# A gated block mixing RWKV-style recurrence, local attention and spatial gating

A Trainium2 kernel in Tile, and a series of changes to it. Each change is traced through the code, then its result is given.

The kernel projects a modulated input in column units of 512, with each fp32 operand split into a high and a low F32R part. Seven generator streams (recurrence chains, solves, preparation, attention, spatial gating, early output weights, and projections with the output product) are interleaved by `drive`. While the code is traced, `Model` simulates the engines: it places tensor-engine operations at once, in program order, and lets `step` choose an order for DVE, ACT, POOL and SP. `finish()` pins these orders with `NOSYNC` edges, while Tile derives the semaphores and gives out the slots of each tag. The outputs of the branches go through the DRAM tiles `ydr` to a final product with `wout`, a scaled residual and a layer norm over sixteen row tiles.

## The inputs

The reference program's inputs, by name, type and shape:

~~~text
x: float32 [1, 2048, 1024]
c: float32 [1, 1024]
w_ada: float32 [1, 1024, 3072]
b_ada: float32 [1, 3072]
w_in: float32 [1, 1024, 3968]
sgu_ln_g: float32 [1, 256]
sgu_ln_b: float32 [1, 256]
w_spatial: float32 [1, 4, 128, 128]
b_spatial: float32 [1, 4, 128]
mu_shift: float32 [1, 1280]
w_decay0: float32 [1, 384]
w_decay2: float32 [1, 64, 384]
a0: float32 [1, 384]
a2: float32 [1, 64, 384]
k_k: float32 [1, 384]
k_a: float32 [1, 384]
r_k: float32 [1, 6, 64]
lnx_g: float32 [1, 384]
lnx_b: float32 [1, 384]
v0: float32 [0, 384]
v1: float32 [0, 384, 32]
v2: float32 [0, 32, 384]
rel_bias: float32 [1, 6, 513]
w_out: float32 [1, 1024, 1024]
ln_g: float32 [1, 1024]
ln_b: float32 [1, 1024]
~~~

## The kernel

This version passes the check below. Parts that the changes do not touch are left out, as marked.

~~~python
import math
from contextlib import ExitStack
import concourse.bass as bass
import concourse.tile as tile
from concourse import mybir
from concourse._compat import with_exitstack
F32 = mybir.dt.float32
F32R = mybir.dt.float32r
AF = mybir.ActivationFunctionType
ALU = mybir.AluOpType
AX = mybir.AxisListType
T = 2048
D = 1024
KT = 8
U = 512
NU = T // U
HALF = 2
C = 64
NOSYNC = mybir.DependencyInfo(mybir.DependencyClass.NoSync, mybir.DependencyReason.DATA)
NC8 = U // C
NKEY = 640
SYNC = mybir.DependencyInfo(mybir.DependencyClass.Sync, mybir.DependencyReason.DATA)
ON_PE = (1,)
LJ = 5
ON_POOL = (3, 5, 7, 9, 11, 13, 15)
AHEAD = [1, 2, 3, 5, 6, 7, 7, 7]
NEW = [2, 2, 2, 1, 0, 0, 0, 0]
EHALF = 0.6065306597126334 / 2
ALPHA = 2.0 ** 0.25
G_U, G_V, G_G = 0, 2, 4
G_R, G_K, G_VB, G_LO, G_GB = 6, 9, 12, 15, 16
G_Q, G_KC, G_VC, G_GC = 19, 22, 25, 28
P_C, P_BADA, P_MULO = 0, 8, 32
P_PAIR, N_PAIR = 33, 10
P_SGU = P_PAIR + 3 * N_PAIR
NPV = P_SGU + 4
K_ID, K_CENT, K_ONES, K_MASK, K_B2, K_WM, K_T0 = 0, 128, 256, 384, 512, 514, 642
NCST = 514
class Op:
    __slots__ = ("eng", "ins", "dur", "lat", "deps", "prio", "seq", "start", "end", "port", "nbytes", "first", "same")
class Model:
    SEM = 0.045
    def __init__(self, tc):
        self.tc = tc
        self.free = dict(PE=0.0, DVE=0.0, ACT=0.0, POOL=0.0, SP=0.0)
        self.port = [0.0, 0.0]
        self.dma = 0.0
        self.pending = {e: [] for e in ("DVE", "ACT", "POOL", "SP")}
        self.order = {e: [] for e in self.pending}
        self.tiles, self.slots, self.byname = {}, {}, {}
        self.prio, self.seq = 0, 0
        self.mode, self.last_mm = None, None
    def alloc(self, ap, tag, bufs):
        s = self.slots.setdefault(tag, [])
        name = ap.tensor.name
        self.tiles[name] = [[], s[-bufs] if len(s) >= bufs else None, s[-1] if s else None, None]
        s.append(name)
    def slot_done(self, tag, bufs):
        s = self.slots.get(tag, [])
        return len(s) < bufs or all(self.done(o) for o, _, _ in self.tiles[s[-bufs]][0])
    def done(self, o):
        return o.end is not None and o.end + o.lat <= self.now + 1e-9
    @property
    def now(self):
        return self.free["PE"]
    @staticmethod
    def box(ap):
        sh = tuple(ap.tensor.shape)
        dims = [(abs(int(s)), int(n)) for s, n in ap.ap]
        off = int(ap.offset)
        if "DRam" in type(ap.tensor).__name__ or not dims:
            return 0, 1, off, off + sum(s * (n - 1) for s, n in dims) + 1
        row = math.prod(sh[1:])
        f = off % row
        return off // row, off // row + dims[0][1], f, f + sum(s * (n - 1) for s, n in dims[1:]) + 1
    def access(self, op, ap, write):
        name = ap.tensor.name
        t = self.tiles.setdefault(name, [[], None, None, None])
        if t[1] is not None:
            for o, _, _ in self.tiles[t[1]][0]:
                (op.same if o.eng == op.eng != "SP" else op.deps).append(o)
            t[1] = None
        if t[3] is None:
            t[3] = op
            if t[2] and self.tiles[t[2]][3] is not op and self.tiles[t[2]][3]:
                op.first.append(self.tiles[t[2]][3])
        elif t[3] is not op:
            op.first.append(t[3])
        b = self.box(ap)
        for o, w, c in t[0]:
            if (w or write) and o is not op:
                if o.eng == op.eng != "SP":
                    op.same.append(o)
                elif b[0] < c[1] and c[0] < b[1] and b[2] < c[3] and c[2] < b[3]:
                    op.deps.append(o)
        t[0].append((op, write, b))
        if len(t[0]) > 60:
            t[0][:] = [x for x in t[0] if x[1] or not self.done(x[0])]
    def add(self, eng, kind, ins, extra=()):
        op = Op()
        op.eng, op.ins, op.prio, op.seq, op.start, op.end, op.port, op.nbytes = eng, ins, self.prio, self.seq, None, None, False, 0
        self.seq += 1
        op.deps, op.first, op.same, op.lat = list(extra), [], [], self.SEM
        aps = lambda z: [x.bass_ap for x in z if hasattr(x, "bass_ap")]
        ins_, outs = aps(ins.ins), aps(ins.outs)
        for a in ins_:
            self.access(op, a, False)
        for a in outs:
            self.access(op, a, True)
        self.byname[ins.name] = op
        size = lambda a: math.prod([int(n) for _, n in a.ap][1:]) if len(a.ap) > 1 else 1
        n = max([size(a) for a in outs + ins_] or [1])
        psum = lambda a: str(a.space).upper().find(bass.MemoryType.PSUM) >= 0
        ps = any(psum(a) for a in ins_ + outs)
        wide = [a for a in ins_ if size(a) > 1 and not psum(a)]
        cols = [a for a in ins_ if size(a) == 1]
        u = 0.0
        if eng == "DVE":
            if kind in ("tensor_copy", "tensor_scalar"):
                fast = not ps and n > 1
                u, op.port = 0.15 + n * (0.00052 if fast else 0.00104), fast
            elif kind == "tensor_tensor_scan":
                u, op.port = 0.15 + n * 0.0021, False
            elif kind == "memset":
                u = 0.09 + n * 0.0005
            else:
                u = 0.15 + n * 0.00104 + (0.06 if kind == "scalar_tensor_tensor" and cols else 0.0)
                u += 0.08 if kind == "tensor_tensor_reduce" else 0.0
                op.port = len(wide) > 1 or (len(wide) == 1 and len(cols) > 0 and not ps)
        elif eng == "ACT":
            u = 0.18 + n * 0.00083 + 0.1 * len(cols) + (0.19 if len(outs) > 1 else 0.0)
        elif eng == "POOL":
            if kind == "memset":
                u = 0.1 + n * 0.00083
            elif kind == "pow":
                u, op.port = 0.4 + 0.155 * n, True
            elif kind == "tensor_scalar":
                u, op.port = 0.1 + n * 0.00093, True
            else:
                u, op.port = 0.19 + n * 0.00215, True
        elif eng == "SP":
            u = 0.06
            op.nbytes = 4 * math.prod([int(c) for _, c in outs[0].ap])
        op.dur = u
        if eng == "PE":
            self.pe(op, kind, ins_, outs)
        else:
            self.pending[eng].append(op)
        return op
    def pe(self, op, kind, ins_, outs):
        while any(d.end is None for d in op.deps + op.first + op.same):
            assert self.step(1e9), "the tensor engine waits for ever"
        t = max([self.free["PE"]] + [d.end + d.lat for d in op.deps])
        n = math.prod([int(c) for _, c in outs[0].ap][1:])
        k = max(int(a.ap[0][1]) for a in ins_)
        m = int(outs[0].ap[0][1])
        up = lambda z: 32 if z <= 32 else 64 if z <= 64 else 128
        mode = up(k), up(m)
        if kind == "transpose":
            c = max(0.00085 * n, 0.05)
        elif any(a.dtype == F32R for a in ins_):
            c = max(n * 0.000417 + 0.017, 0.112)
        elif mode == (128, 128):
            c = 2 * max(n * 0.00083, 0.112)
        else:
            c = max(2 * (0.00083 * n + 0.00083 * m) / ((128 // mode[0]) * (128 // mode[1]) if 32 not in mode else 4), 0.048)
            if mode == (64, 64):
                c *= 2
        if mode != self.mode:
            t += 0.095
        self.mode = mode
        op.start, op.end, op.lat = t, t + c, 0.21
        self.free["PE"] = t + c
    def step(self, t):
        best = None
        for e, p in self.pending.items():
            c = None
            for o in p:
                if any(d.end is None for d in o.deps) or any(d.end is None for d in o.first) or any(d.end is None for d in o.same):
                    continue
                r = max([0.0] + [d.end + d.lat for d in o.deps] + [d.start for d in o.first])
                r = max(r, self.free[e])
                late = r - (0.25 if o.prio >= 5 else 0.0)
                k = (max(late, self.free[e]), -o.prio, o.seq)
                if c is None or k < c[0]:
                    c = k, r, o
            if c and (best is None or c[1] < best[0]):
                best = c[1], c[2]
        if best is None or best[0] > t:
            return False
        s, o = best
        self.pending[o.eng].remove(o)
        if o.port:
            i = 0 if o.eng == "DVE" else 1
            s = max(s, self.port[1 - i])
            self.port[i] = s + o.dur
        o.start = s
        self.free[o.eng] = s + o.dur
        if o.eng == "SP":
            self.dma = max(self.dma, s + 1.4) + o.nbytes / 290e3
            o.end = self.dma + 0.3
        else:
            o.end = s + o.dur
        o.deps = o.first = o.same = ()
        self.order[o.eng].append(o)
        return True
    def advance(self):
        while self.step(self.now):
            pass
    def wait(self, dt=0.05):
        self.free["PE"] += dt
        self.advance()
    def finish(self):
        while self.step(1e9):
            pass
        for e, ops in self.order.items():
            for a, b in zip(ops, ops[1:]):
                self.tc.add_manual_dep(b.ins, a.ins.name, NOSYNC, reason="order of the engine")
class Engine:
    def __init__(self, model, eng, name):
        self.m, self.e, self.n = model, eng, name
    def __getattr__(self, kind):
        f = getattr(self.e, kind)
        def call(*a, **k):
            r = f(*a, **k)
            self.m.add(self.n, "pow" if ALU.pow in a else kind, r.ins)
            return r
        return call
@with_exitstack
def kernel_body(
    ctx: ExitStack, tc: tile.TileContext,
    x: bass.AP, xt: bass.AP, wada: bass.AP, win: bass.AP, wout: bass.AP, pv: bass.AP,
    cst: bass.AP, lora: bass.AP, wst: bass.AP, bsb: bass.AP, btab: bass.AP,
    lng: bass.AP, lnb: bass.AP, out: bass.AP,
):
    nc = tc.nc
    md = Model(tc)
    PE, V, A, G, SP = (Engine(md, e, n) for e, n in ((nc.tensor, "PE"), (nc.vector, "DVE"), (nc.scalar, "ACT"), (nc.gpsimd, "POOL"), (nc.sync, "SP")))
    pool = ctx.enter_context(tc.tile_pool(name="sb", bufs=1))
    psum = ctx.enter_context(tc.tile_pool(name="ps", bufs=1, space=bass.MemoryType.PSUM))
    dram = ctx.enter_context(tc.tile_pool(name="dr", bufs=1, space=bass.MemoryType.DRAM))
    cnt = [0]
    def sb(shape, tag, bufs=1, dt=F32):
        cnt[0] += 1
        t = pool.tile(shape, dt, tag=tag, bufs=bufs, name=f"{tag}_{cnt[0]}")
        md.alloc(t, tag, bufs)
        return t
    def dr(shape, tag, bufs=1):
        cnt[0] += 1
        t = dram.tile(shape, F32, tag=tag, bufs=bufs, name=f"{tag}_{cnt[0]}")
        md.alloc(t, tag, bufs)
        return t
    BANKS = dict(pj=2, at=1, rwp=1, rc=1, sc=1)
    def ps(tag, shape=(128, 512)):
        cnt[0] += 1
        t = psum.tile(list(shape), F32, tag=tag, bufs=BANKS[tag], name=f"{tag}_{cnt[0]}")
        md.alloc(t, "ps_" + tag, BANKS[tag])
        return t
    def pj():
        return ps("pj")
    def at():
        return ps("at")
    def rwp():
        return ps("rwp")
    last_pe = [None]
    last_v = [None]
    def in_order(ins):
        if last_pe[0] is not None:
            tc.add_manual_dep(ins, last_pe[0], NOSYNC, reason="order of the tensor engine")
        last_pe[0] = ins.name
    def mm(o, l, r, start=True, stop=True):
        i = PE.matmul(o, l, r, start=start, stop=stop)
        in_order(i.ins)
        return i.ins
    def tr(o, i, idn):
        in_order(PE.transpose(o, i, idn).ins)
    def R(*aps, banks=()):
        names = [a.tensor.name for a in aps]
        return lambda: (all(md.done(o) for n in names for o, w, _ in md.tiles[n][0] if w)
                        and all(md.slot_done("ps_" + b, BANKS[b]) for b in banks))
# ... lines 281 to 299 left out
    def mod_acc(w, tag="macc", bufs=2):
        acc = sb([128, 128], tag, bufs=bufs)
        V.tensor_scalar(acc, w[0], sc[:, 0:1], None, ALU.mult)
        for k in range(1, KT):
            V.scalar_tensor_tensor(acc, w[k], sc[:, k:k + 1], acc, ALU.mult, ALU.add)
        return acc
    def mod_acc_pool(w, tag, bufs):
        acc = sb([128, 128], tag, bufs=bufs)
        a, b = w
        for n, z in enumerate(w):
            G.tensor_tensor(z, z, sc[:, 4 * n:4 * n + 4].unsqueeze(2).to_broadcast([128, 4, 128]), ALU.mult)
        G.tensor_tensor(a, a, b, ALU.add)
        G.tensor_tensor(a[:, 0:2], a[:, 0:2], a[:, 2:4], ALU.add)
        G.tensor_tensor(acc, a[:, 0], a[:, 1], ALU.add)
        return acc
    def mod_col(pm, acc=None, w=None):
        if w:
            for k in range(KT):
                mm(pm, w[k], sc[:, k:k + 1], k == 0, k == KT - 1)
        else:
            mm(pm, acc, ones1)
# ... lines 321 to 350 left out
    vcar = [dr([128, U], f"vcar{p}") for p in range(3)]
    ydr = [[dr([128, U], f"y{m}_{u}") for u in range(NU)] for m in range(KT)]
    done = set()
    held, let_go = {}, set()
    def room(tag, bufs):
        h = held.setdefault(tag, [])
        return len(h) < bufs or h[-bufs] in let_go
    def take(tag, key):
        held.setdefault(tag, []).append(key)
    def free(*keys):
        let_go.update(keys)
    def until(*keys):
        while not all(k in done for k in keys):
            yield None
    def next_h(u):
        h = ([], [])
        def step(k):
            h_tile(k, u, h)
            if k == KT - 1:
                hcur[:] = [h]
        return step
    hcur = []
    kept = {}
    def keep(g, hi, lo):
        kept[g] = dr([128, 2, KT, 128], f"win{g}")
        for n, parts in enumerate((hi, lo)):
            m = KT // len(parts)
            for i, z in enumerate(parts):
                SP.dma_start(kept[g][:, n, i * m:(i + 1) * m], z.bitcast(F32))
    def raw_w(g):
        wr = sb([128, KT, 128], "wr", bufs=2)
        SP.dma_start(wr, win[g])
        return wr
    def split_w(g, wr):
        wl = sb([128, KT, 128], "wl", bufs=2, dt=F32R)
        wh = sb([128, KT, 128], "wh", bufs=2, dt=F32R)
        if g in kept:
            SP.dma_start(wh.bitcast(F32), kept[g][:, 0])
            SP.dma_start(wl.bitcast(F32), kept[g][:, 1])
            return wh, wl
        G.tensor_scalar(wh, wr, 1.0, 1.0, ALU.mult, ALU.mult)
        G.tensor_tensor(wl, wr, wh.bitcast(F32), ALU.subtract)
        keep(g, [wh], [wl])
        return wh, wl
    def proj(evac, key, tag, bufs, then, wh, wl):
        while not room(tag, bufs):
            yield None
        take(tag, key)
        hh, hl = hcur[0]
        yield R(wh, wl, hh[0], hl[0], banks=("pj",))
        pt = pj()
        for k in range(KT):
            if k:
                yield R(hh[k], hl[k])
            mm(pt, wh[:, k, :], hh[k], k == 0, False)
            mm(pt, wh[:, k, :], hl[k], False, False)
            mm(pt, wl[:, k, :], hh[k], False, k == KT - 1)
            if then:
                then(k)
        got[key] = evac(pt)
        if accs and R(*[acc for _, acc in accs], banks=("pj",))():
            pm = pj()
            for n, (b, acc) in enumerate(accs):
                mod_col(pm[:, n:n + 1], acc)
            b = accs[0][0]
            V.tensor_tensor(mod[:, b:b + len(accs)], pm[:, 0:len(accs)], mod[:, b:b + len(accs)], ALU.add)
            accs.clear()
        done.add(key)
        yield True
    got = {}
    def need(*keys):
        yield from until(*keys)
        yield R(*[got[k] for k in keys])
    def mixer(slot, mucol, tag, bufs):
        def ev(pt):
            m = pvt[:, mucol:mucol + 1]
            o = sb([128, U], tag, bufs=bufs)
            A.activation(o, pt, AF.Copy, scale=omu[:, mucol - P_MULO:mucol - P_MULO + 1])
            V.scalar_tensor_tensor(o[:, 1:U], pt[:, 0:U - 1], m, o[:, 1:U], ALU.mult, ALU.add)
            V.scalar_tensor_tensor(o[:, 0:1], lastc[:, slot:slot + 1], m, o[:, 0:1], ALU.mult, ALU.add)
            V.tensor_copy(lastc[:, slot:slot + 1], pt[:, U - 1:U])
            return o
        return ev
    def gater(tag, bufs):
        def ev(pt):
            o = sb([128, U], tag, bufs=bufs)
            A.activation(o, pt, AF.Tanh, scale=0.5)
            V.scalar_tensor_tensor(o, o, 1.0, pt, ALU.add, ALU.mult)
            return o
        return ev
    def copier(tag, bufs, scale=1.0):
        def ev(pt):
            o = sb([128, U], tag, bufs=bufs)
            A.activation(o, pt, AF.Copy, scale=scale)
            return o
        return ev
    def widen(cols, tag, bufs=1):
        big = sb([128, 4, 2, 64], tag, bufs=bufs)
        V.tensor_copy(big, cols.rearrange("p (i h) -> p i h", h=2).unsqueeze(3).to_broadcast([128, 4, 2, 64]))
        return big
    def spread(big, pt):
        for i in range(4):
            tr(pt[:, i * 128:(i + 1) * 128], big[:, i].rearrange("p h d -> p (h d)"), ident)
        return pt
    def store_y(m, u, o):
        SP.dma_start(ydr[m][u], o)
        done.add(("y", m, u))
    HS = [slice(0, 64), slice(64, 128)]
    OS = [slice(64, 128), slice(0, 64)]
# ... lines 460 to 621 left out
    def rwkv_chain(s):
# ... lines 623 to 629 left out
        sq = sb([128, U], "pq")
        def outputs(c0, pr1):
            cols = lambda c: slice(256 + (c - c0) * C, 256 + (c - c0 + 1) * C)
            for c in range(c0, c0 + 4):
                for h in range(2):
                    mm(pr1[HS[h], cols(c)], sv[:, h, c, :], lr[:, c, 1, h, :], c == c0, False)
            for c in range(c0, c0 + 4):
                for h in range(2):
                    q = HS[h]
                    mm(pr1[q, cols(c)], sav[q, h, c, :], gb[q, c, 1, :], False, c == c0 + 3)
            cs = slice(c0 * C, (c0 + 4) * C)
            A.activation(yg[:, cs], pr1[:, 256:512], AF.Copy, scale=pvt[:, b + 8:b + 9])
            A.activation(sq[:, cs], pr1[:, 256:512], AF.Square)
# ... lines 643 to 688 left out
    def rsq(o, src, mul, eps):
        V.tensor_scalar(o, src, mul, eps, ALU.mult, ALU.add)
        G.tensor_tensor(o, o, half_m[:, 0:o.shape[1]], ALU.pow)
    def attn_unit(p, u):
# ... lines 693 to 714 left out
        def blocks(i):
            b = [(kp, j) for j in range(i, 4)] if u > 0 else []
            return b + [((k, vt), j) for j in range(0, i + 1)]
        def scores(i):
# ... lines 719 to 738 left out
            assert sorted(order) == sorted(a0 + a1)
            def products(todo):
                for h, c0, n, m in todo:
                    qq = slice(64 * h, 64 * h + 64)
                    src, j = bl[n]
                    ins = mm(s[:, c0:c0 + m * 128], q[qq, i * 128:(i + 1) * 128], src[0][qq, j * 128:(j + m) * 128])
                return ins
# ... lines 746 to 751 left out
            def rest():
                if common:
                    tc.add_manual_dep(products(order[-1:]), first, SYNC, reason="one bank, two row tiles")
# ... lines 755 to 766 left out
        def both(i, s):
            pe1 = softmax(i, 1, s)
            return [softmax(i, 0, s), pe1]
# ... lines 770 to 816 left out
    def sgu_unit(j, u):
        keys = [(n, j, u) for n in ("av", "au", "ag")]
        yield from need(*keys)
        v, uu_t, gs = (got[n] for n in keys)
        yield R(v, banks=("at",))
# ... lines 822 to 845 left out
        free(*keys)
    unit = {}
    accs = []
    def gate_cols(b0):
        for b in (b0, b0 + 1):
            w = sb([128, KT, 128], "wr", bufs=2)
            SP.dma_start(w, wada[b])
            accs.append((b, mod_acc([w[:, k, :] for k in range(KT)])))
    def lo_ev(pt):
        lo = mixer(0, P_MULO, "lo", 2)(pt)
        A.activation(lo[0:64], lo[0:64], AF.Tanh)
        return lo
    later = []
    def load_later(o, i):
        d = SP.dma_start(o, i)
        if later:
            tc.add_manual_dep(d.ins, later[0], SYNC, reason="behind the modulation")
            md.byname[d.ins.name].deps.append(md.byname[later[0]])
    def begin():
        b = P_PAIR
        first = [(G_LO, lo_ev, ("lo", 0), "lo"),
                 (G_K, mixer(2, b + 1, "bk_in", 2), ("k", 0, 0), "bk_in"),
                 (G_R, mixer(1, b, "br_in", 2), ("r", 0, 0), "br_in"),
                 (G_VB, mixer(3, b + 2, "bv_in", 2), ("v", 0, 0), "bv_in"),
                 (G_KC, copier("ck_in", 3), ("ck", 0, 0), "ck_in"),
                 (G_VC, copier("cv_in", 2), ("cv", 0, 0), "cv_in"),
                 (G_Q, copier("cq_in", 2, 0.125), ("cq", 0, 0), "cq_in")]
        pts = [pj(), pj(), rwp()]
        sc3 = ps("sc", (128, 1536))
        pts += [sc3[:, n * 512:(n + 1) * 512] for n in range(3)] + [ps("rc")]
        pm = at()
        def whole(tag, bufs=1, dt=F32, parts=1):
            t = sb([128, parts * KT, 128], tag, bufs=bufs, dt=dt)
            return [[t[:, p * KT:(p + 1) * KT]] for p in range(parts)]
        def halves(*tags):
            return [sb([128, 4, 128], t, bufs=n, dt=dt) for t, n, dt in tags]
        def split(t, m):
            n = m // len(t)
            return [z[:, i * (KT // m):(i + 1) * (KT // m)] for z in t for i in range(n)]
        def rows(t):
            return [z[:, 0] for z in split(t, KT)]
        def load(t, src):
            m = KT // len(t)
            for n, z in enumerate(t):
                SP.dma_start(z, src[:, n * m:(n + 1) * m])
        homes = [whole("wh", 2, F32R) + whole("wl", 2, F32R) for _ in range(2)]
        homes += [whole("lr", 2, F32R, 2) for _ in range(2)]
        homes += [whole(t0, 1, F32R) + whole(t1, 1, F32R) for t0, t1 in (("sv", "sav"), ("bt", "bk"))]
        homes.append([halves(("vt", 3, F32R), ("vt", 3, F32R)), halves(("vt", 3, F32R), ("ra", 1, F32R))])
        ws = []
        def weights(n):
            if n % 5 < 2:
                raw = whole("wr", 2)[0]
            else:
                raw = halves(*[(("ck_in", "tmp", "rc")[n % 5 - 2], (3, 2, 2)[n % 5 - 2], F32)] * 2)
            load(raw, win[first[n][0]])
            m = max(len(raw), len(homes[n][0]))
            hi, lo, z = (split(t, m) for t in (*homes[n], raw))
            for i in range(m):
# ... lines 905 to 908 left out
        def stage(n):
            n %= 6
            if n < 3:
                return whole("pT" if n == 2 else "gb", 1 if n == 2 else 2)[0]
            tag = ("bon", "gate", "gateb")[n - 3]
            return halves((tag, 2, F32), (tag, 2, F32))
        h = ([], [])
        hcur.append(h)
        def products(n, ks):
            wh, wl = ws[n]
            for k in ks:
                mm(pts[n], wh[k], h[0][k], k == 0, False)
                mm(pts[n], wh[k], h[1][k], False, False)
                mm(pts[n], wl[k], h[0][k], False, k == KT - 1)
        def modulation(j):
            for i in range(2):
# ... lines 925 to 937 left out
            if j == LJ:
                later.append(last_v[0])
            for _ in range(NEW[j]):
                weights(len(ws))
        made = [0] * len(first)
        modulation(0)
        at_j = 0
        for j in range(KT):
            there = len(ws)
            while at_j < AHEAD[j]:
                at_j += 1
                modulation(at_j)
            for n in range(there):
                products(n, range(made[n], j + 1))
                made[n] = j + 1
        for pt, (_, ev, key, tag) in zip(pts, first):
            take(tag, key)
            got[key] = ev(pt)
            done.add(key)
    def groups():
        for u in range(NU):
            if u:
                yield G_LO, lo_ev, ("lo", u), "lo", 2, None
            for w in ORDER[u]:
                p = int(w[1])
                if w[0] == "B":
                    b = P_PAIR + p * N_PAIR
                    yield G_K + p, mixer(2 + 3 * p, b + 1, "bk_in", 2), ("k", p, u), "bk_in", 2, None
                    yield G_R + p, mixer(1 + 3 * p, b + 0, "br_in", 2), ("r", p, u), "br_in", 2, None
                    yield G_VB + p, mixer(3 + 3 * p, b + 2, "bv_in", 2), ("v", p, u), "bv_in", 2, None
                elif w[0] == "G":
                    yield G_GB + p, gater("gateb", 2), ("gb", p, u), "gateb", 2, None
                elif w[0] == "C":
                    yield G_KC + p, copier("ck_in", 3), ("ck", p, u), "ck_in", 2, None
                    yield G_VC + p, copier("cv_in", 2), ("cv", p, u), "cv_in", 2, None
                    yield G_Q + p, copier("cq_in", 2, 0.125), ("cq", p, u), "cq_in", 2, None
                    yield G_GC + p, gater("gate", 2), ("cg", p, u), "gate", 2, ((u, p) if u in (1, 2) and p < 2 else None)
                else:
                    yield G_V + p, copier("cv_in", 2), ("av", p, u), "cv_in", 2, None
                    yield G_U + p, copier("cq_in", 2), ("au", p, u), "cq_in", 2, None
                    yield G_G + p, gater("gate", 2), ("ag", p, u), "gate", 2, ("next", u + 1) if w == ORDER[u][-1] and u + 1 < NU else None
    def projections():
        todo = [z for z in groups() if z[2] not in done]
        raw = lambda n: raw_w(todo[n][0]) if n < len(todo) and todo[n][0] not in kept else None
        raws = [raw(0), raw(1)]
        ws = split_w(todo[0][0], raws.pop(0))
        for n, (g, evac, key, tag, bufs, what) in enumerate(todo):
            raws.append(raw(n + 2))
            cur, wr = ws, raws.pop(0)
            if n + 1 < len(todo):
                ws = split_w(todo[n + 1][0], wr)
            then = next_h(what[1]) if what and what[0] == "next" else None
            yield from proj(evac, key, tag, bufs, then, *cur)
            if what and not then:
                u, p = what
                gate_cols(16 + 4 * (u - 1) + 2 * p)
    begin()
    lora_t = sb([128, 384], "lora")
    load_later(lora_t, lora)
    wsm = sb([128, 4, 128], "wsm")
    load_later(wsm, wst)
    wmask = sb([128, 128], "ti")
    load_later(wmask, cst[:, K_WM:K_WM + 128])
    for g in range(4):
        V.tensor_tensor(wsm[:, g, :], wsm[:, g, :], wmask, ALU.mult)
    bst = sb([128, 2, 128], "bst")
    load_later(bst, bsb)
    onesq = sb([128, 64], "rhs")
# ... lines 1006 to 1011 left out
    ORDER = [["B0", "C0", "G0", "B1", "C1", "G1", "C2", "A0", "B2", "G2", "A1"],
             ["B0", "C0", "G0", "B1", "C1", "G1", "A0", "B2", "C2", "G2", "A1"],
             ["B0", "C0", "G0", "B1", "C1", "G1", "A0", "B2", "C2", "G2", "A1"],
             ["B0", "B1", "G0", "C0", "B2", "G1", "A0", "C1", "G2", "C2", "A1"]]
    uorder = [(int(w[1]), u) for u in range(NU) for w in ORDER[u] if w[0] == "B"]
    def prepare():
        for n, (p, u) in enumerate(uorder):
            if n > 1:
                yield from until(("post",) + uorder[n - 2])
            yield from rwkv_prep(p, u, uorder[n - 1] if n else None)
            if n:
                yield from until(("chain",) + uorder[n - 1])
            yield from rwkv_late(unit[p, u])
            done.add(("late", p, u))
    def solves():
        for p, u in uorder:
            yield from until(("sent", p, u))
            yield from rwkv_solve(unit[p, u])
            done.add(("solved", p, u))
    def chains():
        for p, u in uorder:
            yield from until(("late", p, u), ("solved", p, u))
            yield from rwkv_chain(unit[p, u])
            done.add(("chain", p, u))
            yield from rwkv_post(unit[p, u])
            done.add(("post", p, u))
    def attention():
        for u in range(NU):
            for w in ORDER[u]:
                if w[0] == "C":
                    yield from attn_unit(int(w[1]), u)
        done.add("attended")
    def gating():
        for u in range(NU):
            for w in ORDER[u]:
                if w[0] == "A":
                    yield from sgu_unit(int(w[1]), u)
        done.add("gated")
    def drive(streams):
        gens = [[g, True, prio] for g, prio in streams]
        idle = 0.0
        while gens:
            md.advance()
            moved = False
            for e in list(gens):
                if e[1] is not None and e[1] is not True and not e[1]():
                    continue
                t0 = md.now
                md.prio = e[2]
                try:
                    e[1] = next(e[0])
                except StopIteration:
                    gens.remove(e)
                    moved = True
                    break
                if e[1] is not None or md.now > t0:
                    moved = True
                    break
            if moved:
                idle = 0.0
            else:
                md.wait()
                idle += 0.05
                assert idle < 200, "no stream can go on"
        md.finish()
    wo = {}
    def split_out(n, k2, homes):
        wr = sb([128, 2, U], "wr", bufs=2)
        SP.dma_start(wr, wout[:, k2:k2 + 2, n * 512:(n + 1) * 512])
        V.tensor_tensor(wr, wr, g1[0][:, n * 512:(n + 1) * 512].unsqueeze(1).to_broadcast([128, 2, U]), ALU.mult)
        for k in (k2, k2 + 1):
            hi, lw = homes[2 * k], homes[2 * k + 1]
            A.copy(hi, wr[:, k - k2, :])
            (V if k % 2 else G).tensor_tensor(lw, wr[:, k - k2, :], hi.bitcast(F32), ALU.subtract)
            wo[n, k] = hi, lw
    g1 = []
    def early_out():
        yield from until(("late",) + uorder[-1], ("solved",) + uorder[-1])
        g1.append(sb([128, D], "ns"))
        for n0 in range(2):
            yield R(banks=("rwp",))
            pt = rwp()
            for n in range(4):
                gcol = sb([128, 128], "ti" if n % 2 else "pr")
                V.tensor_copy(gcol, mod[:, 16 + 4 * n0 + n:17 + 4 * n0 + n].to_broadcast([128, 128]))
                yield R(gcol)
                tr(pt[:, n * 128:(n + 1) * 128], gcol, ident)
            A.copy(g1[0][:, n0 * 512:(n0 + 1) * 512], pt)
        homes = []
        for tag, bufs in (("bk", 1), ("gb", 2)):
            t = sb([128, 2, U], tag, bufs=bufs, dt=F32R)
            homes += [t[:, 0], t[:, 1]]
        for tag, bufs in (("bk_in", 2), ("br_in", 2), ("bv_in", 2), ("rc", 2), ("ra", 1), ("rb", 1), ("rd", 1), ("e1", 1)):
            homes += [sb([128, U], tag, bufs=bufs, dt=F32R) for _ in range(bufs)]
        for k2 in range(0, KT, 2):
            split_out(1, k2, homes)
            yield R(homes[2 * k2 + 1])
        done.add("wo1")
    def outputs():
        yield from projections()
        homes = []
        for k in range(KT):
            homes += [sb([128, U], f"hh{k}", dt=F32R), sb([128, U], f"hl{k}", dt=F32R)]
        yield from until("wo1")
        ln_t = []
        open_t = []
        def load_y(t, last):
            u, i = t // 4, t % 4
            yr = sb([128, KT, 128], "wr", bufs=2)
            for k in range(KT):
                SP.dma_start(yr[:, k, :], ydr[k][u][:, i * 128:(i + 1) * 128])
            yh = sb([128, KT, 128], "wh", bufs=2, dt=F32R)
            yl = sb([128, KT, 128], "wl", bufs=2, dt=F32R)
            V.tensor_copy(yh, yr)
            V.tensor_tensor(yl, yr, yh.bitcast(F32), ALU.subtract)
            if t < 2:
                xr = [sb([128, 512], "lo" if t else "h32", bufs=2) for _ in range(2)]
            else:
                xr = [sb([128, 512], tag, bufs=3) for tag in ("ck_in", "vt")]
            w = 256 if last else 512
            stt = sb([128, D // w, 6], "bns", bufs=3)
            row = slice(t * 128, (t + 1) * 128)
            for n in range(2):
                SP.dma_start(xr[n], x[row, n * 512:(n + 1) * 512])
            open_t.append((row, xr, stt, w))
            return yh, yl, xr, stt, w
        def matmuls(yh, yl, xr, stt, w, last):
            for n, c0, m in ((1, 0, 512), (0, 0, w), (0, w, w))[:3 if last else 2]:
                yield R(yh, yl, banks=("pj",))
                pt = pj()[:, 0:m]
                for k in range(KT):
                    yield R(*wo[n, k])
                    woh, wol = (z[:, c0:c0 + m] for z in wo[n, k])
                    mm(pt, yh[:, k, :], woh, k == 0, False)
                    mm(pt, yh[:, k, :], wol, False, False)
                    mm(pt, yl[:, k, :], woh, False, k == KT - 1)
                o = xr[n][:, c0:c0 + m]
                V.scalar_tensor_tensor(o, o, ALPHA, pt, ALU.mult, ALU.add)
                for j in range(0, m, w):
                    V.bn_stats(stt[:, (n * 512 + c0 + j) // w, :], o[:, j:j + w])
        def finish():
            row, xr, stt, w = open_t.pop(0)
            mv = sb([128, 4], "mv", bufs=2)
            rstd = mv[:, 2:4]
            V.bn_aggr(mv[:, 0:2], stt.rearrange("p a b -> p (a b)"))
            rsq(rstd[:, 0:1], mv[:, 1:2], 1.0, 1e-5)
            V.scalar_tensor_tensor(rstd[:, 1:2], mv[:, 0:1], -1.0, rstd[:, 0:1], ALU.mult, ALU.mult)
            for c in range(0, D, w):
                cs = slice(c, c + w)
                o = xr[c // 512][:, c % 512:c % 512 + w]
                A.activation(o, o, AF.Identity, bias=rstd[:, 1:2], scale=rstd[:, 0:1])
                V.tensor_tensor(o, o, ln_t[0][:, 0, cs], ALU.mult)
                (G if w == 512 or c % 512 else V).tensor_tensor(o, o, ln_t[0][:, 1, cs], ALU.add)
                SP.dma_start(out[row, cs], o)
        there = lambda t: all(("y", m, t // 4) in done for m in range(KT))
        last = T // 128 - 1
        nxt = None
        for t in range(last + 1):
            while not there(t):
                yield None
            y = nxt or load_y(t, t == last)
            if not t:
                for k2 in range(0, KT, 2):
                    split_out(0, k2, homes)
            nxt = load_y(t + 1, t + 1 == last) if t < last and there(t + 1) else None
            yield from matmuls(*y, t == last)
            if t == 1:
                yield from until("attended", "gated")
                ln_t.append(sb([128, 2, D], "lr", bufs=2))
                SP.dma_start(ln_t[0][:, 0], lng.partition_broadcast(128))
                SP.dma_start(ln_t[0][:, 1], lnb.partition_broadcast(128))
                finish()
            if t:
                finish()
    drive([(chains(), 7), (solves(), 2), (prepare(), 4), (attention(), 5), (gating(), 5), (early_out(), 1), (outputs(), 6)])
def _layout(inp):
    import numpy as np
    f = lambda n: np.asarray(inp[n])
    x = f("x")[0]
    wada = np.ascontiguousarray(f("w_ada")[0].reshape(8, 128, 24, 128).transpose(2, 1, 0, 3))
    win = np.ascontiguousarray(f("w_in")[0].reshape(8, 128, 31, 128).transpose(2, 1, 0, 3))
    wout = np.ascontiguousarray(f("w_out")[0].reshape(8, 128, 1024).transpose(1, 0, 2))
    pv = np.zeros((128, NPV), np.float32)
    pv[:, P_C:P_C + 8] = f("c")[0].reshape(8, 128).T
    pv[:, P_BADA:P_BADA + 24] = f("b_ada")[0].reshape(24, 128).T
    mu = f("mu_shift")[0]
    pv[:, P_MULO] = mu[1152:1280]
    for p in range(3):
        s = slice(128 * p, 128 * p + 128)
        cols = [mu[0:384][s], mu[384:768][s], mu[768:1152][s]]
        cols += [f(n)[0].reshape(-1)[s] for n in ("w_decay0", "a0", "k_k", "k_a", "r_k", "lnx_g", "lnx_b")]
        for i, cc in enumerate(cols):
            pv[:, P_PAIR + p * N_PAIR + i] = cc
    for j in range(2):
        s = slice(128 * j, 128 * j + 128)
        pv[:, P_SGU + j] = f("sgu_ln_g")[0][s]
        pv[:, P_SGU + 2 + j] = f("sgu_ln_b")[0][s]
    cst = np.zeros((128, K_T0 + 256), np.float32)
    i = np.arange(128)
    same = (i[:, None] // 64) == (i[None, :] // 64)
    cst[:, K_ID:K_ID + 128] = np.eye(128)
    cst[:, K_CENT:K_CENT + 128] = np.eye(128) - same / 64.0
    cst[:, K_ONES:K_ONES + 128] = same
    sidx, tidx = i[:, None] % 64, np.arange(64)[None, :]
    cst[:, K_MASK:K_MASK + 64] = sidx < tidx
    cst[:, K_MASK + 64:K_MASK + 128] = sidx <= tidx
    cst[:, K_WM:K_WM + 128] = i[:, None] <= i[None, :]
    t0 = np.zeros((128, 8, 32), np.float32)
    for pp in range(128):
        for j in range(8):
            t0[pp, j, (pp // 32) * 8 + j] = 1.0
    cst[:, K_T0:K_T0 + 256] = t0.reshape(128, 256)
    cst[:64, K_B2] = 1.0
    cst[64:, K_B2 + 1] = 1.0
    lora = np.concatenate([f("w_decay2")[0], f("a2")[0]], axis=0)
    wst = np.ascontiguousarray(f("w_spatial")[0].transpose(2, 0, 1))
    bsb = np.ascontiguousarray(np.repeat(f("b_spatial")[0], 64, axis=0).reshape(2, 128, 128).transpose(1, 0, 2))
    qi, ki = np.arange(128)[:, None], np.arange(640)[None, :]
    idx = np.clip(qi + 512 - ki, -256, 256) + 256
    dead = ((qi < 64) & (ki >= 576)) | ((qi >= 64) & (ki < 64))
    btab = np.ascontiguousarray(np.where(dead[None], np.float32(-1e30), f("rel_bias")[0][:, idx]))
    return dict(x=x, xt=np.ascontiguousarray(x.T), wada=wada, win=win, wout=wout, pv=pv, cst=cst, lora=lora, wst=wst, bsb=bsb, btab=btab,
                lng=f("ln_g")[0], lnb=f("ln_b")[0])
_INS = ["x", "xt", "wada", "win", "wout", "pv", "cst", "lora", "wst", "bsb", "btab", "lng", "lnb"]
def kernel(**inputs):
# ... lines 1237 to 1243 left out
    for name in _INS:
        a = _np.ascontiguousarray(laid[name])
        arrays[f"in_{name}_dram"] = a
        args.append(nc.dram_tensor(f"in_{name}_dram", a.shape, mybir.dt.from_np(a.dtype), kind="ExternalInput").ap())
    args.append(nc.dram_tensor("out_0_dram", (T, D), F32, kind="ExternalOutput").ap())
# ... lines 1249 to 1253 left out
~~~

## The check

Each version is built for the chip and then run in the instruction-level simulator with its race detector on. The run must end, and the outputs must be finite and agree with the reference within bounds. A version can fail by a data race (a PSUM bank conflict among them), a semaphore race, a deadlock, NaN or inf, wrong values, a read of memory that it has not written, or a refusal by the build. The simulator fills memory that was never written with NaN and refuses most reads of bytes that still belong to an earlier tile. Tile gives a tile its slot at its first write; tiles of one tag take their slots in the order in which the code first writes them, while other ready work may be reordered; a deadlock over slots is found when the kernel is built.

## Change 1, to the kernel above

This one passes the check and is taken as given; a later change starts from it.

~~~diff
--- before.py
+++ after.py
@@ -84,8 +84,6 @@
             t[3] = op
             if t[2] and self.tiles[t[2]][3] is not op and self.tiles[t[2]][3]:
                 op.first.append(self.tiles[t[2]][3])
-        elif t[3] is not op:
-            op.first.append(t[3])
         b = self.box(ap)
         for o, w, c in t[0]:
             if (w or write) and o is not op:
@@ -377,25 +375,29 @@
             m = KT // len(parts)
             for i, z in enumerate(parts):
                 SP.dma_start(kept[g][:, n, i * m:(i + 1) * m], z.bitcast(F32))
-    def raw_w(g):
-        wr = sb([128, KT, 128], "wr", bufs=2)
-        SP.dma_start(wr, win[g])
-        return wr
-    def split_w(g, wr):
+    def split_w(g):
         wl = sb([128, KT, 128], "wl", bufs=2, dt=F32R)
         wh = sb([128, KT, 128], "wh", bufs=2, dt=F32R)
         if g in kept:
             SP.dma_start(wh.bitcast(F32), kept[g][:, 0])
             SP.dma_start(wl.bitcast(F32), kept[g][:, 1])
             return wh, wl
+        wr = sb([128, KT, 128], "wr", bufs=2)
+        SP.dma_start(wr, win[g])
         G.tensor_scalar(wh, wr, 1.0, 1.0, ALU.mult, ALU.mult)
         G.tensor_tensor(wl, wr, wh.bitcast(F32), ALU.subtract)
         keep(g, [wh], [wl])
         return wh, wl
-    def proj(evac, key, tag, bufs, then, wh, wl):
-        while not room(tag, bufs):
+    def proj(g, evac, key, tag=None, bufs=1, then=None):
+        if key in done:
+            return
+        while tag and not room(tag, bufs):
             yield None
-        take(tag, key)
+        if tag:
+            take(tag, key)
+        wh, wl = split_w(g)
+        while not hcur:
+            yield None
         hh, hl = hcur[0]
         yield R(wh, wl, hh[0], hl[0], banks=("pj",))
         pt = pj()
@@ -954,43 +956,34 @@
             take(tag, key)
             got[key] = ev(pt)
             done.add(key)
-    def groups():
+    def projections():
         for u in range(NU):
             if u:
-                yield G_LO, lo_ev, ("lo", u), "lo", 2, None
+                while not room("lo", 2):
+                    yield None
+                take("lo", ("lo", u))
+                yield from proj(G_LO, lo_ev, ("lo", u))
             for w in ORDER[u]:
                 p = int(w[1])
                 if w[0] == "B":
                     b = P_PAIR + p * N_PAIR
-                    yield G_K + p, mixer(2 + 3 * p, b + 1, "bk_in", 2), ("k", p, u), "bk_in", 2, None
-                    yield G_R + p, mixer(1 + 3 * p, b + 0, "br_in", 2), ("r", p, u), "br_in", 2, None
-                    yield G_VB + p, mixer(3 + 3 * p, b + 2, "bv_in", 2), ("v", p, u), "bv_in", 2, None
+                    yield from proj(G_K + p, mixer(2 + 3 * p, b + 1, "bk_in", 2), ("k", p, u), "bk_in", 2)
+                    yield from proj(G_R + p, mixer(1 + 3 * p, b + 0, "br_in", 2), ("r", p, u), "br_in", 2)
+                    yield from proj(G_VB + p, mixer(3 + 3 * p, b + 2, "bv_in", 2), ("v", p, u), "bv_in", 2)
                 elif w[0] == "G":
-                    yield G_GB + p, gater("gateb", 2), ("gb", p, u), "gateb", 2, None
+                    yield from proj(G_GB + p, gater("gateb", 2), ("gb", p, u), "gateb", 2)
                 elif w[0] == "C":
-                    yield G_KC + p, copier("ck_in", 3), ("ck", p, u), "ck_in", 2, None
-                    yield G_VC + p, copier("cv_in", 2), ("cv", p, u), "cv_in", 2, None
-                    yield G_Q + p, copier("cq_in", 2, 0.125), ("cq", p, u), "cq_in", 2, None
-                    yield G_GC + p, gater("gate", 2), ("cg", p, u), "gate", 2, ((u, p) if u in (1, 2) and p < 2 else None)
+                    yield from proj(G_KC + p, copier("ck_in", 3), ("ck", p, u), "ck_in", 2)
+                    yield from proj(G_VC + p, copier("cv_in", 2), ("cv", p, u), "cv_in", 2)
+                    yield from proj(G_Q + p, copier("cq_in", 2, 0.125), ("cq", p, u), "cq_in", 2)
+                    yield from proj(G_GC + p, gater("gate", 2), ("cg", p, u), "gate", 2)
                 else:
-                    yield G_V + p, copier("cv_in", 2), ("av", p, u), "cv_in", 2, None
-                    yield G_U + p, copier("cq_in", 2), ("au", p, u), "cq_in", 2, None
-                    yield G_G + p, gater("gate", 2), ("ag", p, u), "gate", 2, ("next", u + 1) if w == ORDER[u][-1] and u + 1 < NU else None
-    def projections():
-        todo = [z for z in groups() if z[2] not in done]
-        raw = lambda n: raw_w(todo[n][0]) if n < len(todo) and todo[n][0] not in kept else None
-        raws = [raw(0), raw(1)]
-        ws = split_w(todo[0][0], raws.pop(0))
-        for n, (g, evac, key, tag, bufs, what) in enumerate(todo):
-            raws.append(raw(n + 2))
-            cur, wr = ws, raws.pop(0)
-            if n + 1 < len(todo):
-                ws = split_w(todo[n + 1][0], wr)
-            then = next_h(what[1]) if what and what[0] == "next" else None
-            yield from proj(evac, key, tag, bufs, then, *cur)
-            if what and not then:
-                u, p = what
-                gate_cols(16 + 4 * (u - 1) + 2 * p)
+                    yield from proj(G_V + p, copier("cv_in", 2), ("av", p, u), "cv_in", 2)
+                    yield from proj(G_U + p, copier("cq_in", 2), ("au", p, u), "cq_in", 2)
+                    yield from proj(G_G + p, gater("gate", 2), ("ag", p, u), "gate", 2,
+                                    next_h(u + 1) if w == ORDER[u][-1] and u + 1 < NU else None)
+                if u in (1, 2) and w in ("C0", "C1"):
+                    gate_cols(16 + 4 * (u - 1) + 2 * p)
     begin()
     lora_t = sb([128, 384], "lora")
     load_later(lora_t, lora)
@@ -1129,7 +1122,7 @@
             else:
                 xr = [sb([128, 512], tag, bufs=3) for tag in ("ck_in", "vt")]
             w = 256 if last else 512
-            stt = sb([128, D // w, 6], "bns", bufs=3)
+            stt = sb([128, D // w, 6], "bns", bufs=2)
             row = slice(t * 128, (t + 1) * 128)
             for n in range(2):
                 SP.dma_start(xr[n], x[row, n * 512:(n + 1) * 512])
@@ -1173,8 +1166,7 @@
             if not t:
                 for k2 in range(0, KT, 2):
                     split_out(0, k2, homes)
-            nxt = load_y(t + 1, t + 1 == last) if t < last and there(t + 1) else None
-            yield from matmuls(*y, t == last)
+            yield from matmuls(*y, t == T // 128 - 1)
             if t == 1:
                 yield from until("attended", "gated")
                 ln_t.append(sb([128, 2, D], "lr", bufs=2))
@@ -1183,7 +1175,7 @@
                 finish()
             if t:
                 finish()
-    drive([(chains(), 7), (solves(), 2), (prepare(), 4), (attention(), 5), (gating(), 5), (early_out(), 1), (outputs(), 6)])
+    drive([(chains(), 6), (solves(), 5), (prepare(), 4), (attention(), 3), (gating(), 2), (early_out(), 1), (outputs(), 4)])
 def _layout(inp):
     import numpy as np
     f = lambda n: np.asarray(inp[n])
~~~

## Change 2, on top of change 1

This one passes the check and is taken as given; some later changes start from it.

~~~diff
--- before.py
+++ after.py
@@ -146,7 +146,7 @@
             self.pending[eng].append(op)
         return op
     def pe(self, op, kind, ins_, outs):
-        while any(d.end is None for d in op.deps + op.first + op.same):
+        while any(d.end is None for d in op.deps + op.first):
             assert self.step(1e9), "the tensor engine waits for ever"
         t = max([self.free["PE"]] + [d.end + d.lat for d in op.deps])
         n = math.prod([int(c) for _, c in outs[0].ap][1:])
@@ -1156,13 +1156,9 @@
                 V.tensor_tensor(o, o, ln_t[0][:, 0, cs], ALU.mult)
                 (G if w == 512 or c % 512 else V).tensor_tensor(o, o, ln_t[0][:, 1, cs], ALU.add)
                 SP.dma_start(out[row, cs], o)
-        there = lambda t: all(("y", m, t // 4) in done for m in range(KT))
-        last = T // 128 - 1
-        nxt = None
-        for t in range(last + 1):
-            while not there(t):
-                yield None
-            y = nxt or load_y(t, t == last)
+        for t in range(T // 128):
+            yield from until(*[("y", m, t // 4) for m in range(KT)])
+            y = load_y(t, t == T // 128 - 1)
             if not t:
                 for k2 in range(0, KT, 2):
                     split_out(0, k2, homes)
~~~

## Change 3, on top of change 2

~~~diff
--- before.py
+++ after.py
@@ -146,7 +146,7 @@
             self.pending[eng].append(op)
         return op
     def pe(self, op, kind, ins_, outs):
-        while any(d.end is None for d in op.deps + op.first):
+        while any(d.end is None for d in op.deps + op.first + op.same):
             assert self.step(1e9), "the tensor engine waits for ever"
         t = max([self.free["PE"]] + [d.end + d.lat for d in op.deps])
         n = math.prod([int(c) for _, c in outs[0].ap][1:])
@@ -1122,7 +1122,7 @@
             else:
                 xr = [sb([128, 512], tag, bufs=3) for tag in ("ck_in", "vt")]
             w = 256 if last else 512
-            stt = sb([128, D // w, 6], "bns", bufs=2)
+            stt = sb([128, D // w, 6], "bns", bufs=3)
             row = slice(t * 128, (t + 1) * 128)
             for n in range(2):
                 SP.dma_start(xr[n], x[row, n * 512:(n + 1) * 512])
~~~

The change puts `op.same` back into the wait of `Model.pe` and raises the `bns` tag in `load_y` from two buffers to three. Two things are to be checked: whether SBUF has room for a third `bns` slot beside all the other tags, and whether every operation in `op.same` of a tensor-engine operation can be placed before that operation is.

The largest `stt` is `[128, 4, 6]` in fp32, for the last row tile with `w = 256`, which is 96 bytes a partition. The kernel above already asks for three `bns` slots. The version it starts from has the same tags with the same `bufs` in SBUF, apart from `bns` at two. The third slot therefore brings back a footprint that the pool has room for.

`op.same` of a tensor-engine operation holds tensor-engine operations only, by `o.eng == op.eng != "SP"`. Each received its `end` in `pe` when it was added, so the longer condition never adds a step. With three slots, `alloc` makes `s[-3]` the earlier holder instead of `s[-2]`. Row `t` first writes `stt` with `bn_stats` behind its own matmuls. The `bn_aggr` of row `t - 2` was issued by `finish()` before `load_y` of row `t`; it is ready earlier, has the same priority and a lower `seq`. `step` places it first without the dropped wait, so the pinned DVE order stays the same, while Tile has one slot wait fewer. No new circle can form.

Verdict: it passes the check.

Result: the version passed the check.

## Change 4, on top of change 2

~~~diff
--- before.py
+++ after.py
@@ -146,7 +146,7 @@
             self.pending[eng].append(op)
         return op
     def pe(self, op, kind, ins_, outs):
-        while any(d.end is None for d in op.deps + op.first):
+        while any(d.end is None for d in op.deps + op.first + op.same):
             assert self.step(1e9), "the tensor engine waits for ever"
         t = max([self.free["PE"]] + [d.end + d.lat for d in op.deps])
         n = math.prod([int(c) for _, c in outs[0].ap][1:])
@@ -174,7 +174,7 @@
         for e, p in self.pending.items():
             c = None
             for o in p:
-                if any(d.end is None for d in o.deps) or any(d.end is None for d in o.first) or any(d.end is None for d in o.same):
+                if any(d.end is None for d in o.deps) or any(d.end is None for d in o.first):
                     continue
                 r = max([0.0] + [d.end + d.lat for d in o.deps] + [d.start for d in o.first])
                 r = max(r, self.free[e])
@@ -199,7 +199,7 @@
             o.end = self.dma + 0.3
         else:
             o.end = s + o.dur
-        o.deps = o.first = o.same = ()
+        o.deps = o.first = ()
         self.order[o.eng].append(o)
         return True
     def advance(self):
~~~

The change restores `op.same` in `Model.pe`, but drops it from the readiness test in `Model.step` and from the fields cleared there. Two things are to be checked: whether `step` still places operations of one engine that share a tile in program order, and whether a tile's first write is placed after the same engine's accesses to the tile that held its slot.

In `matmuls`, `V.scalar_tensor_tensor(o, o, ALPHA, pt, ALU.mult, ALU.add)` writes `o`, and `V.bn_stats` reads it. Both are DVE operations, so `access` records that order in `op.same` alone. In `o.deps` the `bn_stats` has only the SP load of `xr`; the writer has the last matmul. From row 12 on, all eight `y` keys of the last unit exist and the DVE serves only `outputs`. The 24 matmuls of half `n = 0` take 24 × 0.2305 = 5.5 µs, against 1.4 µs of DVE work for half 1, so the DVE is free when they end. The writer is ready 0.21 µs after `now`, while `bn_stats` is ready already. `step` places `bn_stats` first.

`finish()` pins the writer behind `bn_stats`. Tile's data dependency makes `bn_stats` wait for the writer of `o`. The writer waits for `bn_stats` through the pinned edge, and the build deadlocks.

The second place has lost its guard too: `bn_stats` into a reused `bns` slot has the earlier tile's `bn_aggr` only in `op.same`, which `step` no longer reads.

Verdict: it deadlocks.

Result: the version deadlocked.

~~~text
DeadlockException: Deadlock detected!
  line 1237, in kernel: with _tile.TileContext(nc, schedule_with_timeline_sim=True) as tc:
~~~

## Change 5, to the kernel above

~~~diff
--- before.py
+++ after.py
@@ -1129,7 +1129,7 @@
             else:
                 xr = [sb([128, 512], tag, bufs=3) for tag in ("ck_in", "vt")]
             w = 256 if last else 512
-            stt = sb([128, D // w, 6], "bns", bufs=3)
+            stt = sb([128, D // w, 6], "bns", bufs=2)
             row = slice(t * 128, (t + 1) * 128)
             for n in range(2):
                 SP.dma_start(xr[n], x[row, n * 512:(n + 1) * 512])
~~~

The change lowers the `bns` tag of `stt` in `load_y` from three buffers to two. Two things are to be checked: whether no third `stt` is first written by `bn_stats` before `finish()` has issued the `bn_aggr` that frees a slot, and whether the `load_y` that runs ahead for the next row tile takes no `bns` slot while two row tiles are open.

`sb` in `load_y` only names an `stt`; its slot is taken at the first `V.bn_stats` in `matmuls`. Round `t = 0` writes the first tile and calls no `finish()`. Round `t = 1` writes the second, then calls `finish()` twice, and each call pops one entry of `open_t` and issues `V.bn_aggr` on that `stt`. Only then does round 2 run its `matmuls` and write a third tile. From there each round writes one `stt` and closes it with its own `finish()`. At most two are live.

`nxt = load_y(t + 1, ...)` runs before `matmuls` of row `t`, but it issues DMAs and the two DVE operations on `yr`, none of which touches `stt`. The tile ahead is named without holding a `bns` slot. In `alloc` the earlier holder becomes `s[-2]`, so the first `bn_stats` of row 2 lists row 0's `bn_aggr` in `op.same`. `step` places it only after that one. The pinned DVE order and the slot wait point the same way, so two slots suffice.

Verdict: it passes the check.

Result: the version passed the check.
